# A change to a kernel

A Trainium2 kernel in raw Bass. Each change is traced through the code before it is run; then its result is given, and at the end why.

## The inputs

From the reference program:

~~~python
D_MODEL = 1024
BATCH = 1
SEQ = 1024
DEPTH = 1
POOL_WINDOWS = (2, 4, 8, 16)
POOL_GROUPS = len(POOL_WINDOWS)
POOL_WIDTH = D_MODEL
POOL_GROUP_DIM = POOL_WIDTH // POOL_GROUPS
SSM_EXPAND = 2
SSM_INNER = SSM_EXPAND * D_MODEL
SSM_HEAD_DIM = 64
SSM_HEADS = SSM_INNER // SSM_HEAD_DIM
SSM_GROUPS = 8
SSM_HEADS_PER_GROUP = SSM_HEADS // SSM_GROUPS
SSM_STATE = 128
SSM_CONV = 4
SSM_CHUNK = 128
SSM_CONV_DIM = SSM_INNER + 2 * SSM_GROUPS * SSM_STATE
SSM_NORM_GROUP = SSM_INNER // SSM_GROUPS
N_BRANCHES = 2
SPLITS = (
    POOL_WIDTH,
    POOL_WIDTH + SSM_INNER,
    POOL_WIDTH + SSM_INNER + SSM_CONV_DIM,
    POOL_WIDTH + SSM_INNER + SSM_CONV_DIM + SSM_HEADS,
    POOL_WIDTH + SSM_INNER + SSM_CONV_DIM + SSM_HEADS + D_MODEL,
)
IN_COLS = POOL_WIDTH + SSM_INNER + SSM_CONV_DIM + SSM_HEADS + N_BRANCHES * D_MODEL
PEER_HEADS = 8
PEER_KEYS = 128
PEER_EXPERTS = PEER_KEYS * PEER_KEYS
PEER_QUERY = 256
PEER_HALF = PEER_QUERY // 2
PEER_TOPK = 16
def setup_inputs(seed: int = 0) -> dict:
    key = jax.random.key(seed)
    ks = jax.random.split(key, 20)
    f32 = jnp.float32
    nrm = lambda k, shape, scale: jax.random.normal(k, shape, f32) * scale
    dt0 = jnp.exp(jax.random.uniform(ks[6], (DEPTH, SSM_HEADS), f32)
                  * (math.log(0.1) - math.log(0.001)) + math.log(0.001))
    return {
        "x": nrm(ks[0], (BATCH, SEQ, D_MODEL), 1.0),
        "w_in": nrm(ks[1], (DEPTH, D_MODEL, IN_COLS), D_MODEL ** -0.5),
        "pool_w": nrm(ks[2], (DEPTH, POOL_GROUPS, POOL_GROUP_DIM, POOL_GROUP_DIM), POOL_GROUP_DIM ** -0.5),
        "pool_scale": 1.0 + nrm(ks[3], (DEPTH, POOL_WIDTH), 0.02),
        "conv_w": nrm(ks[4], (DEPTH, SSM_CONV, SSM_CONV_DIM), SSM_CONV ** -0.5),
        "conv_b": nrm(ks[5], (DEPTH, SSM_CONV_DIM), 0.02),
        "dt_bias": dt0 + jnp.log(-jnp.expm1(-dt0)),
        "a_log": jnp.log(jax.random.uniform(ks[7], (DEPTH, SSM_HEADS), f32, 1.0, 16.0)),
        "d_skip": 1.0 + nrm(ks[8], (DEPTH, SSM_HEADS), 0.02),
        "ssm_norm_w": 1.0 + nrm(ks[9], (DEPTH, SSM_INNER), 0.02),
        "ssm_out": nrm(ks[10], (DEPTH, SSM_INNER, D_MODEL), SSM_INNER ** -0.5),
        "w_out": nrm(ks[11], (DEPTH, D_MODEL, D_MODEL), D_MODEL ** -0.5 * DN_BETA),
        "ln1_g": 1.0 + nrm(ks[12], (DEPTH, D_MODEL), 0.02),
        "ln1_b": nrm(ks[13], (DEPTH, D_MODEL), 0.02),
        "w_q": nrm(ks[14], (DEPTH, D_MODEL, PEER_HEADS * PEER_QUERY), D_MODEL ** -0.5),
        "sub_keys": nrm(ks[15], (DEPTH, 2, PEER_KEYS, PEER_HALF), PEER_HALF ** -0.5),
        "expert_u": nrm(ks[16], (DEPTH, PEER_EXPERTS, D_MODEL), D_MODEL ** -0.5),
        "expert_v": nrm(ks[17], (DEPTH, PEER_EXPERTS, D_MODEL), DN_BETA),
        "ln2_g": 1.0 + nrm(ks[18], (DEPTH, D_MODEL), 0.02),
        "ln2_b": nrm(ks[19], (DEPTH, D_MODEL), 0.02),
    }
def setup_inputs(seed=0):
    import zlib
    import numpy as np
    out = dict(_drawn_inputs(seed))
    spreads = {}
    factors = {'pool_scale': 3.237, 'd_skip': 3.517, 'ssm_norm_w': 2.791, 'ln2_g': 2.907, 'ln2_b': 2.842}
    for name, (base, spread) in spreads.items():
        noise = np.random.default_rng([zlib.crc32(name.encode()), seed]).standard_normal(out[name].shape)
        drawn = base * np.exp(spread * noise) if base else spread * noise
        out[name] = __import__('jax').numpy.asarray(drawn.astype(out[name].dtype))
    for name, factor in factors.items():
        out[name] = (out[name] * factor).astype(out[name].dtype)
    return out
~~~

## The kernel

This version passes the check below. Parts that the changes do not touch are left out, as marked.

~~~python
from contextlib import ExitStack
import concourse.bass as bass
from concourse import mybir
ALU = mybir.AluOpType
ACT = mybir.ActivationFunctionType
AX = mybir.AxisListType
F32 = mybir.dt.float32
I32 = mybir.dt.int32
U32 = mybir.dt.uint32
BF16 = mybir.dt.bfloat16
ds = bass.ds
P = 128
SEQ = 1024
D = 1024
KD = D // P
T = 256
NT = T // P
CHUNK = (1, 1, 2, 2, 2)
# ... lines 19 to 25 left out
HD = 64
GROUPS = 8
HG = HEADS // GROUPS
GW = HG * HD
TAPS = 4
PH = 8
KEYS = 128
# ... lines 33 to 42 left out
LOWEST = -3.4028234663852886e38
RING = 4
AJ = 4
BA, BC, BW, BD = 8 * AJ, 12, 4, 8
BLOCKS = BA + BC + BW + BD
MA, MC, MW, MD = 12, 8, 4, 8
TA, TW, TD = 12, 4, 8
ROWS = 12
DIAGS = 8
HALF = P // 2
LEAD = 28
PAIRED = 800
GROUP = 4
LEAD2 = 7
WIDE = 10
AHEAD = 5
TILE = PH * TOPK
PAIRS = TILES * TILE
WIDTHS = ((128, 28, 16, 42, 24), (40, 6, 6, 12, 12), (88, 16, 10, 34, 32), (124, 26, 16, 40, 38), (128, 28, 16, 42, 42))
EARLY = 24
BEGIN = [EARLY + sum(map(sum, WIDTHS[1:c])) - (0 if c else sum(WIDTHS[0])) for c in range(NC)]
END = EARLY + sum(map(sum, WIDTHS[1:]))
PA, PC, PW, PD = 32, 7, 16, 42
ATC = AJ * PA
ATW = ATC + 4 * PC
ATD = ATW + PW
EDGES = (0, ATC, ATW, ATD, ATD + PD, ATD + 2 * PD)
def step(c, off):
    stage = max(n for n in range(5) if EDGES[n] <= max(off, 0))
    length = EDGES[stage + 1] - EDGES[stage]
    return BEGIN[c] + sum(WIDTHS[c][:stage]) + (off - EDGES[stage]) * WIDTHS[c][stage] // length
def position(p):
    c = max(c for c in range(NC) if BEGIN[c] <= p)
    at = p - BEGIN[c]
    for stage, width in enumerate(WIDTHS[c]):
        if at < width:
            return c, EDGES[stage] + at * (EDGES[stage + 1] - EDGES[stage]) // width
        at -= width
def step_of_v(q):
    if q >= PAIRED:
        return q + LEAD2
    return min(q + LEAD, PAIRED)
DECAYS = (7, 8, 10, 11)
CONV = (0, 1, 3, 4)
FILL = 3
def made_main(c, m):
    if CHUNK[c] == NT:
        return True
    if m < AJ * MA:
        return m % MA not in DECAYS[2:]
    return not AJ * MA + MC + 2 <= m < AJ * MA + MC + 4
def made_turn(c, m):
    if m < AJ * TA:
        return not (c < FILL and m % TA in CONV or CHUNK[c] < NT and m % TA in (6, 9))
    return CHUNK[c] == NT or not AJ * TA + 2 <= m < AJ * TA + 4
def ordinals(made, n):
    table, total = [], 0
    for c in range(NC):
        table.append([])
        for m in range(n):
            table[c].append(total)
            total += made(c, m)
    return table + [[total]]
MAIN_AT = ordinals(made_main, AJ * MA + MC + MW + MD)
TURN_AT = ordinals(made_turn, AJ * TA + TW + TD)
def where(q):
    tile = q // TILE
    c = max(c for c in range(NC) if FIRST[c] <= tile)
    return c, tile - FIRST[c], q // TOPK - FIRST[c] * PH
def share_of_pe(p):
    if p >= END:
        return 0.6
    c, off = position(p)
    if off < ATC:
        return SHARES[c][0] if off % PA >= 19 else 0.0
    if off < ATW:
        return 0.0
    if off < ATD:
        return SHARES[c][1]
    return SHARES[c][2] if off < ATD + 30 else SHARES[c][3]
SHARES = ((0.0, 0.0, 0.0, 0.0), (0.3, 0.7, 1.0, 1.0), (0.3, 0.7, 1.0, 1.0), (0.8, 0.8, 1.0, 1.0), (0.8, 0.8, 1.0, 1.0))
def assign_rows():
    on_pe, due = [], 0.0
    for q in range(PAIRS):
        due += share_of_pe(step_of_v(q))
# ... lines 128 to 135 left out
    for p in range(PAIRED + 1):
        steps = [(0, p)] if p < PAIRED else []
        while at < PAIRED and step_of_v(at) == p:
            steps.append((1, at))
            at += 1
        for table, q in steps:
# ... lines 142 to 176 left out
    used, place_of, before, entry = {}, [], [], {}
# ... lines 178 to 200 left out
def build(nc, x, xt, wblocks, wdt, poolw, pscale, convw, convb, dtb, alog, dskip, normw,
          ln1g, ln1b, ln2g, ln2b, subkt, eu, ev, euv, out):
    with ExitStack() as ctx:
# ... lines 204 to 215 left out
        xT = sb("xT", [P, KD, T])
# ... lines 217 to 261 left out
        xd, xdd = (scr[:, a * 2 * GW:(a + 1) * 2 * GW].rearrange("p (b n) -> p b n", b=2) for a in range(2))
        yt1, yt2 = sb("yt1", [P, GW]), sb("yt2", [P, GW])
# ... lines 264 to 302 left out
        both = [ring[r][:, :, :].rearrange("p k n -> p (k n)") for r in range(RING)]
        both += [late[:, 0:2 * D], late[:, 2 * D:4 * D], early[:, :], merged[:, :, :].rearrange("p k t -> p (k t)"), zy[:, :],
                 xT[:, :, :].rearrange("p k t -> p (k t)")]
# ... lines 306 to 317 left out
        block_done = sem("block_done")
# ... lines 319 to 321 left out
        main_free = sem("main_free")
# ... lines 323 to 350 left out
        BANKS = 2
# ... lines 352 to 373 left out
        def emptied(eng, c, m):
            eng.wait_ge(main_free, mains(c, m) + BANKS)
# ... lines 376 to 397 left out
        def _(sp):
            def load_blocks(c, b):
                for r in range(RING):
                    sp.wait_ge(block_done, c * BLOCKS + b + r + 1)
# ... lines 402 to 405 left out
            def load_constants():
                for dst_, src in ((wdt_s[:, :, :], wdt), (dtb_s[:, :], dtb.to_broadcast([P, HEADS])),
# ... lines 408 to 411 left out
                    sp.dma_start(dst_, src).then_inc(const_dma, 16)
            def load_xt(c):
                sp.dma_start(xT[:, :, 0:CHUNK[c] * P], xt[:, :, ds(FIRST[c] * P, CHUNK[c] * P)]).then_inc(xt_ready, 16)
            def superchunk(c):
# ... lines 416 to 432 left out
                sp.wait_ge(block_done, c * BLOCKS + BA + BC + RING)
# ... lines 434 to 444 left out
        def _(pool):
# ... lines 446 to 478 left out
            for n, (q, _, _) in enumerate(BOTH):
                (c, _, u), k = where(q), q % TOPK
                r = n % BOTHS
                if n == 0:
                    pool.wait_ge(block_done, NC * BLOCKS + RING)
# ... lines 484 to 497 left out
        def _(pe):
# ... lines 499 to 501 left out
            def bank(c, m, n):
                pe.wait_ge(main_free, mains(c, m + n) + 1)
                return main[mains(c, m + n) % BANKS]
# ... lines 505 to 507 left out
            def channels(c, dst_, w, src):
                tc = CHUNK[c] * P
                for ct in range(2):
                    for k in range(KD):
                        last = pe.matmul(dst_[:, ct * tc:(ct + 1) * tc], w[:, k, ct * P:(ct + 1) * P], src[:, k, 0:tc],
                                         start=(k == 0), stop=(k == KD - 1))
                return last
            def tokens(c, dst_, w, src):
                for t in range(CHUNK[c]):
                    for k in range(KD):
                        last = pe.matmul(dst_[:, t * 256:(t + 1) * 256], src[:, k, t * P:(t + 1) * P], w[:, k, :],
                                         start=(k == 0), stop=(k == KD - 1))
                return last
            def dt_product(c):
                pe.wait_ge(xt_ready, (c + 1) * 16)
                pe.wait_ge(st_used, scans(c, 0, 0) + STATE)
                for t in range(CHUNK[c]):
                    for k in range(KD):
                        last = pe.matmul(stbank[:, 256 + t * HEADS:256 + (t + 1) * HEADS], xT[:, k, t * P:(t + 1) * P],
# ... lines 527 to 533 left out
            def scan_scores(c, j, s):
                t, gg = s // 2, s % 2
                lbank = bank(c, j * MA, DECAYS[s])
                pe.matmul(lbank[:, :], ident_short[:, :], mask4, start=True, stop=False,
                          skip_group_check=True)
                for h in range(HG):
                    last = pe.matmul(lbank[:, h * P:(h + 1) * P],
                                     adtc[:, t, gg * HG + h:gg * HG + h + 1].to_broadcast([P, P]), upper[:, :],
                                     start=False, stop=(h == HG - 1), skip_group_check=True)
                last.then_inc(l_ready, 1)
            def scan_outputs(c, j, s):
# ... lines 545 to 552 left out
                pe.matmul(ybank[:, GW:2 * GW], CT[:, gg, t * P:(t + 1) * P],
                          state[:, ds(j * 2 * GW + gg * GW, GW)], start=True, stop=False, skip_group_check=True)
# ... lines 555 to 563 left out
                pe.matmul(stbank[:, 0:GW], btok[:, t, gg * P:(gg + 1) * P], xdd[:, s % 2, :],
# ... lines 565 to 591 left out
            def until(p):
                nonlocal at
                while at < PAIRS and step_of_v(at) < p:
                    if ON_PE[at]:
                        sum_row(at)
                    at += 1
            def ahead(c, j):
                return 2 if j and CHUNK[c] == NT else 0
            def block_ahead(c, j, n):
                if n >= ahead(c, j):
                    return
                channels(c, bank(c, j * MA, n), block_in(c, j * (8 // RING), n), xT).then_inc(block_done, 1)
            def front_a1(c, j, blocks):
                o = place(c, j * PA)
                tc = CHUNK[c] * P
                for n in blocks:
                    until(o((0, 2, 4, 6, 9, 13, 16)[n]))
                    if n < ahead(c, j):
                        continue
                    w = block_in(c, j * (8 // RING), n)
                    dst_ = bank(c, j * MA, n)
                    (tokens if n == 6 else channels)(c, dst_, w, xT).then_inc(block_done, 1)
                    if n >= 3 and c >= FILL:
                        convolve(c, j, n - 3)
                    if n == 4:
                        pe.wait_ge(pw_ready, (c * AJ + j + 1) * 16)
                        pe.wait_ge(pool_done, c * AJ + j + 1)
                        dst_ = turn_bank(c, j * TA, 2)
                        for ct in range(2):
                            for k in range(2):
                                last = pe.matmul(dst_[:, ct * tc:(ct + 1) * tc], pw[:, k, ct * P:(ct + 1) * P],
                                                 pooled[:, k, 0:tc], start=(k == 0), stop=(k == 1))
                        last.then_inc(turn_ready, 1)
            def front_a2(c, j):
                o = place(c, j * PA)
                nt = CHUNK[c]
                until(o(19))
                if c >= FILL:
                    unturned(pe, c, j * TA + 2)
                else:
                    pe.wait_ge(conv_out, (c * AJ + j) * 4 + 2)
                for t in range(nt):
                    dst_ = turn_bank(c, j * TA, 5 + t)
                    for ct in range(4):
                        last = pe.transpose(dst_[:, ct * P:(ct + 1) * P], xs[:, ct, t * P:(t + 1) * P], ident[:, :])
                    last.then_inc(turn_ready, 1)
                if c >= FILL:
                    unturned(pe, c, j * TA + 5)
                else:
                    pe.wait_ge(conv_out, (c * AJ + j) * 4 + 4)
                dst_ = turn_bank(c, j * TA, 7)
                for t in range(nt):
                    for ct in range(2):
                        last = pe.transpose(dst_[:, t * 256 + ct * P:t * 256 + (ct + 1) * P],
                                            BT[:, ct, t * P:(t + 1) * P], ident[:, :])
                last.then_inc(turn_ready, 1)
                for t in range(nt):
                    dst_ = turn_bank(c, j * TA, 8 + t)
                    for gg in range(2):
                        last = pe.matmul(dst_[:, gg * P:(gg + 1) * P], BT[:, gg, t * P:(t + 1) * P],
                                         CT[:, gg, t * P:(t + 1) * P], start=True, stop=True)
                    last.then_inc(turn_ready, 1)
                pe.wait_ge(adtc_ready, c * AJ + j + 1)
                unturned(pe, c, j * TA + 8)
                scan_scores(c, j, 0)
                for s in range(2 * nt):
                    if s < 2 * nt - 1:
                        scan_scores(c, j, s + 1)
                    if j + 1 < AJ and s >= 2:
                        block_ahead(c, j + 1, s - 2)
                    until(o((22, 25, 28, 30)[s]))
                    if c and j == 0 and s == 0:
                        pe.wait_ge(row_free, number(0, BEGIN[c] - 1))
                    scan_outputs(c, j, s)
                    if s == 0:
                        w = block_in(c, j * (8 // RING), 7)
                        tokens(c, bank(c, j * MA, 9), w, xT).then_inc(block_done, 1)
            def front_a3(c, j):
                until(step(c, (j + 1) * PA + 3))
                pe.wait_ge(yn_ready, c * AJ + j + 1)
                for gg in range(2):
                    dst_ = turn_bank(c, j * TA, 10 + gg)
                    for ct in range(2):
                        for t in range(CHUNK[c]):
                            last = pe.transpose(dst_[:, (ct * CHUNK[c] + t) * P:(ct * CHUNK[c] + t + 1) * P],
                                                yg[:, t, gg * GW + ct * P:gg * GW + (ct + 1) * P], ident[:, :])
                    last.then_inc(turn_ready, 1)
            def front_pair(c, q):
                o = place(c, ATC + q * PC)
                until(o(0))
                w = block_in(c, BA // RING, 3 * q)
                dst_ = bank(c, AJ * MA, 2 * q)
                channels(c, dst_, w, xT).then_inc(block_done, 1)
                if q == 0:
                    front_a3(c, AJ - 1)
                    unturned(pe, c, AJ * TA)
                until(o(3))
                lo, hi = block_in(c, BA // RING, 3 * q + 1), block_in(c, BA // RING, 3 * q + 2)
                dst_ = bank(c, AJ * MA, 2 * q + 1)
                tc = CHUNK[c] * P
                for ct in range(2):
                    for k in range(2 * KD):
                        last = pe.matmul(dst_[:, ct * tc:(ct + 1) * tc], (lo, hi)[k // KD][:, k % KD, ct * P:(ct + 1) * P],
                                         yT[:, k, 0:tc], start=(k == 0), stop=(k == 2 * KD - 1))
                last.then_inc(block_done, 2)
            def front_w(c):
                o = place(c, ATW)
                pe.wait_ge(pair_merged, (c + 1) * 4)
                for t in range(CHUNK[c]):
                    for half in range(2):
                        until(o(4 * t + 2 * half))
                        dst_ = bank(c, AJ * MA + MC, 2 * t + half)
                        for n in range(2):
                            w = block_in(c, (BA + BC) // RING, 2 * half + n)
                            for k in range(KD):
                                last = pe.matmul(dst_[:, n * 256:(n + 1) * 256], merged[:, k, t * P:(t + 1) * P], w[:, k, :],
                                                 start=(k == 0), stop=(k == KD - 1))
                        last.then_inc(w_made, 1)
                    if t == CHUNK[c] - 1:
                        pe.wait_ge(w_made, 2 * FIRST[c + 1])
                        pe.sem_inc(block_done, BW)
# ... lines 713 to 725 left out
            def front_d(c):
                def query(i, hh):
                    w = block_in(c, (BA + BC + BW) // RING + i, hh)
                    dst_ = bank(c, AJ * MA + MC + MW + i * 4, hh)
                    channels(c, dst_, w, hT).then_inc(block_done, 1)
                def score(i, hh):
                    emptied(pe, c, AJ * MA + MC + MW + i * 4 + hh + 1)
# ... lines 733 to 742 left out
                query(0, 0)
                until(o(2))
                if c + 1 < NC:
                    dt_sums(c + 1)
                score(0, 0)
                until(o(4))
                query(0, 1)
                until(o(6))
                query(0, 2)
                until(o(8))
                score(0, 1)
                until(o(10))
                query(0, 3)
                until(o(12))
                score(0, 2)
                until(o(15))
                score(0, 3)
                for p in range(16, PD - 8, 2):
                    until(o(p))
                o = place(c, ATD + PD)
                until(o(-8))
                query(1, 0)
                until(o(-6))
                query(1, 1)
                until(o(-4))
                score(1, 0)
                until(o(-3))
                query(1, 2)
                until(o(-1))
                score(1, 1)
                until(o(1))
                query(1, 3)
                until(o(4))
                score(1, 2)
                until(o(8))
                score(1, 3)
                until(o(PD))
            pe.sem_inc(block_done, RING)
            pe.sem_inc(turn_ready, TURNED)
# ... lines 782 to 788 stand in the diff
                        pe.wait_ge(const_dma, 16 * NCONST)
                        pe.wait_ge(const_made, 11)
                        pe.wait_ge(dve_ready, 1)
                        dt_product(0)
                        front_a1(c, j, range(2, 3))
# ... lines 794 to 800 stand in the diff
                front_w(c)
                front_d(c)
            until(PAIRS + LEAD2)
        @block.scalar
        def _(act):
            def filled(c, blocks, m):
                act.wait_ge(block_done, c * BLOCKS + blocks + RING)
                return main[mains(c, m) % BANKS]
            def turned(c, m, n):
                act.wait_ge(turn_ready, turns(c, m + n) + 1 + TURNED)
                return turn[turns(c, m + n) % BANKS]
            def silu_conv(c, j, n):
                tc = CHUNK[c] * P
                dst_ = (xs[:, 0:2, 0:tc], xs[:, 2:4, 0:tc], BT[:, :, 0:tc], CT[:, :, 0:tc])[n]
                if c < FILL:
                    act.wait_ge(conv_sum, (c * AJ + j) * 4 + n + 1)
                    for ct in range(2):
                        last = act.activation(dst_[:, ct, :], dst_[:, ct, :], ACT.Silu,
                                              bias=cbias[:, ds(j * 8 + n * 2 + ct, 1)])
                    last.then_inc(conv_out, 1)
                    return
                src = turned(c, j * TA, CONV[n])
                for ct in range(2):
                    last = act.activation(dst_[:, ct, :], src[:, ct * tc:(ct + 1) * tc], ACT.Silu,
                                          bias=cbias[:, ds(j * 8 + n * 2 + ct, 1)])
                last.then_inc(turn_free, 1)
            def conv_weights(c, j, n):
                if c < FILL:
                    return
                for ct in range(2):
                    for k in range(TAPS):
                        last = act.activation(cdiag[:, ct, k, :], ident[:, :], ACT.Copy,
                                              scale=cw[:, ds(j * 8 + n * 2 + ct, 1), k:k + 1].rearrange("p a b -> p (a b)"))
                last.then_inc(conv_raw, 1)
            def raw_conv(c, j, n):
                tc = CHUNK[c] * P
                src = filled(c, j * 8 + n + 3, j * MA + n + 2)[:, 0:2 * tc].rearrange("p (a t) -> p a t", a=2)
                tail = ctail[:, ds(j * 8 + n * 2, 2), :]
                last = act.copy(craw[:, n % 2, :, 3:3 + tc], src)
                if c < FILL:
                    for ct in range(2):
                        last = act.activation(conv_tile(n)[:, ct, 0:tc], src[:, ct, :], ACT.Copy,
# ... lines 843 to 896 left out
            def until(p):
                nonlocal at
                for o in range(at, p):
                    for n, (_, first, begin, _) in enumerate(BANKED):
                        if not first and o == begin - SETTLE + 1:
                            bank_h(n)
                    g, k = divmod(o - 18, TOPK)
                    if k == 0 and 0 <= g < PAIRED // TOPK - 1:
                        gelu(g * TOPK, TOPK)
                    if o < PAIRED:
                        if 0 <= o + AHEAD - LEAD and ON_PE[o + AHEAD - LEAD]:
                            diagonal(o + AHEAD - LEAD)
                    elif o == PAIRED:
                        gelu(PAIRED - TOPK, TOPK)
                        for q in range(PAIRED + AHEAD - LEAD, PAIRED):
                            if ON_PE[q]:
                                diagonal(q)
                    else:
                        if o % GROUP == 0 and o <= PAIRS:
                            gelu(o - GROUP, GROUP)
                        if PAIRED <= o + 1 - LEAD2 < PAIRS and ON_PE[o + 1 - LEAD2]:
                            diagonal(o + 1 - LEAD2)
                    for t in range(TILES):
                        if o == step_of_v((t + 1) * TILE - 1) + 4:
                            tile_std(t)
                        if o == step_of_v((t + 1) * TILE - 1) + 9:
                            tile_out(t)
                at = max(at, p)
            def front_a1(c, j):
                o = place(c, j * PA)
                until(o(2))
                tc = CHUNK[c] * P
                src = filled(c, j * 8 + 1, j * MA)[:, 0:2 * tc].rearrange("p (a t) -> p a t", a=2)
                tail = ptail[:, ds(j * 2, 2), :]
                if c and j == 0:
                    act.wait_ge(row_free, guests_done(c - 1, False, 0, GUESTS))
                    if guests_done(c - 1, True, 0, GUESTS):
                        act.wait_ge(row_free_pe, guests_done(c - 1, True, 0, GUESTS))
                act.copy(praw[:, :, HALO:HALO + tc], src).then_inc(main_free, 1)
                act.copy(praw[:, :, 0:HALO], tail)
                act.drain()
                act.copy(tail, praw[:, :, tc:tc + HALO]).then_inc(pool_raw, 1)
# ... lines 939 to 944 stand in the diff
                until(o(6))
                raw_conv(c, j, 0)
# ... lines 947 to 954 stand in the diff
                conv_weights(c, j, 1)
            def silu_z(c, j, g):
                nt = CHUNK[c]
                src = filled(c, j * 8 + 7 + g, j * MA + 6 + 3 * g)[:, 0:nt * GW].rearrange("p (t n) -> p t n", t=nt)
                act.activation(zs[:, 0:nt, g * GW:(g + 1) * GW], src, ACT.Silu).then_inc(main_free, 1)
            def front_a2(c, j):
                o = place(c, j * PA)
                nt, tc = CHUNK[c], CHUNK[c] * P
                until(o(12))
                raw_conv(c, j, 2)
                silu_conv(c, j, 1)
                conv_weights(c, j, 2)
                src = turned(c, j * TA, 2)
                for ct in range(2):
                    last = act.activation(asb[:, ct, 0:tc], src[:, ct * tc:(ct + 1) * tc], ACT.Copy,
                                          scale=psc[:, ds(j * 2 + ct, 1)])
                last.then_inc(turn_free, 1)
                until(o(15))
                raw_conv(c, j, 3)
                silu_conv(c, j, 2)
                conv_weights(c, j, 3)
                for ct in range(4):
                    last = act.activation(ddiag[:, ct, :], ident[:, :], ACT.Copy, scale=dsk[:, ds(j * 4 + ct, 1)])
                last.then_inc(ddiag_ready, 1)
                until(o(18))
                silu_z(c, j, 0)
                silu_conv(c, j, 3)
                for t in range(nt):
                    act.copy(xtok[:, t, :], turned(c, j * TA, 5 + t)[:, :]).then_inc(turn_free, 1)
                act.copy(btok[:, 0:nt, :], turned(c, j * TA, 7)[:, 0:nt * 256].rearrange("p (t n) -> p t n", t=nt)
                         ).then_inc(turn_free, 1)
                until(o(20))
                for t in range(nt):
                    act.copy(cbs[:, 2 * t:2 * t + 2, :],
                             turned(c, j * TA, 8 + t)[:, 0:2 * P].rearrange("p (g l) -> p g l", g=2)).then_inc(turn_free, 1)
            def decays(c, j, s):
                n = scans(c, j, s)
                act.wait_ge(l_ready, n + 1)
                act.wait_ge(m_done, n + 1)
                t, gg = s // 2, s % 2
                lbank = main[mains(c, j * MA + DECAYS[s]) % BANKS]
                for h in range(HG):
                    last = act.activation(lexp[:, s % 2, h, :], lbank[:, h * P:(h + 1) * P], ACT.Exp,
                                          bias=nacum[:, ds(t * HEADS + j * 2 * HG + gg * HG + h, 1)])
                last.then_inc(main_free, 1)
            def front_a3(c, j):
                o = place(c, j * PA)
                steps = 2 * CHUNK[c]
# ... lines 1003 to 1009 stand in the diff
                    act.wait_ge(gated, scans(c, j, s) + 1)
                    act.activation(yT[:, j * 4 + s, 0:GW], yg[:, s // 2, (s % 2) * GW:(s % 2 + 1) * GW], ACT.Square,
                                   accum_out=rms[:, s:s + 1])
                act.drain()
                act.activation(rms[:, 0:steps], rms[:, 0:steps], ACT.Sqrt, bias=eps[:, :], scale=1.0 / GW
                               ).then_inc(rms_sqrt, 1)
                act.wait_ge(rms_rstd, c * AJ + j + 1)
                for s in range(steps):
                    y = yg[:, s // 2, (s % 2) * GW:(s % 2 + 1) * GW]
                    last = act.activation(y, y, ACT.Copy, scale=rmsr[:, s:s + 1])
                last.then_inc(yn_ready, 1)
            def turned_y(c, j):
                tc = CHUNK[c] * P
                for gg in range(2):
                    src = turned(c, j * TA, 10 + gg)
                    for ct in range(2):
                        k = j * 4 + gg * 2 + ct
                        last = act.activation(yT[:, ds(k, 1), 0:tc], src[:, ct * tc:(ct + 1) * tc].unsqueeze(1), ACT.Copy,
                                              scale=nw[:, ds(k, 1)])
                    last.then_inc(turn_free, 1)
            def front_pair(c, q):
                o = place(c, ATC + q * PC)
                until(o(2))
                if q >= 2:
                    act.wait_ge(pair_merged, c * 4 + q - 1)
                n = 2 * CHUNK[c] * P
                flat = lexp[:, q % 2, :, :].rearrange("p a b -> p (a b)")[:, 0:n]
                act.activation(flat, filled(c, BA + 3 * q + 1, AJ * MA + 2 * q)[:, 0:n], ACT.Sigmoid).then_inc(main_free, 1)
                if q == 0:
                    turned_y(c, AJ - 1)
                until(o(5))
                flat = mm[:, q % 2, :, :].rearrange("p a b -> p (a b)")[:, 0:n]
                act.copy(flat, filled(c, BA + 3 * q + 3, AJ * MA + 2 * q + 1)[:, 0:n]).then_inc(main_free, 1)
            def front_w(c):
                o = place(c, ATW)
                if c >= 2:
                    act.wait_ge(row_free, number(0, FIRST[c - 1] * TILE - 1))
                for t in range(CHUNK[c]):
                    for half in range(2):
                        until(o(3 + 4 * t + half))
                        act.wait_ge(w_made, 2 * (FIRST[c] + t) + half + 1)
                        src = main[mains(c, AJ * MA + MC + 2 * t + half) % BANKS]
                        act.copy(hb[c % 2][:, t, half * 512:(half + 1) * 512], src[:, :]).then_inc(main_free, 1)
# ... lines 1053 to 1055 left out
                for t in range(CHUNK[c]):
                    until(o((12, 15)[t]))
                    for half in range(2):
                        src = turned(c, AJ * TA, 2 * t + half)[:, :].rearrange("p (k l) -> p k l", k=4)
                        act.copy(hT[:, 4 * half:4 * half + 4, t * P:(t + 1) * P], src).then_inc(turn_free, 1)
            def front_d(c):
                def query(i, hh):
                    tc = CHUNK[c] * P
                    src = filled(c, BA + BC + BW + i * 4 + hh + 1, AJ * MA + MC + MW + i * 4 + hh
                                 )[:, 0:2 * tc].rearrange("p (a t) -> p a t", a=2)
                    act.copy(qT[:, hh % 2, :, 0:tc], src).then_inc(main_free, 1)
                def score(i, hh):
                    n = 2 * CHUNK[c]
                    src = turned(c, AJ * TA + TW + i * 4, hh)[:, 0:n * KEYS].rearrange("p (a n) -> p a n", a=n)
                    act.wait_ge(topk_done, c * PH + i * 4 + hh + 1)
                    act.copy(ssb[:, hh % 2, 0:n, :], src).then_inc(turn_free, 1)
# ... lines 1072 to 1126 left out
            for c in range(NC):
                for j in range(AJ):
                    front_a1(c, j)
# ... lines 1130 to 1138 left out
        def _(dve):
            def front_dt(c):
                nt = CHUNK[c]
                nth = nt * HEADS
                v, e, u, l, dt, ad, na, de = (a[:, 0:nth] for a in (dtv, dte, dtu, dtl, dt_, adt, nacum, dst))
                dve.wait_ge(dt_proj, c + 1)
                dve.tensor_tensor(v.rearrange("p (t h) -> p t h", t=nt),
                                  stbank[:, 256:256 + nth].rearrange("p (t h) -> p t h", t=nt),
                                  dtb_s[:, :].unsqueeze(1).to_broadcast([P, nt, HEADS]), ALU.add)
# ... lines 1148 to 1168 left out
                dve.tensor_tensor(ad.rearrange("p (t h) -> p t h", t=nt), dt.rearrange("p (t h) -> p t h", t=nt),
                                  a_s[:, :].unsqueeze(1).to_broadcast([P, nt, HEADS]), ALU.mult).then_inc(adt_ready, 1)
# ... lines 1171 to 1179 left out
            def pooling(c, j, first):
# ... lines 1181 to 1185 left out
                src, dst_, reach = praw, psa, 1
                for w in range(j + 1):
                    lo = 2 * reach - 1
                    dve.tensor_tensor(dst_[:, :, lo:E], src[:, :, lo:E], src[:, :, lo - reach:E - reach], ALU.add)
                    dve.drain()
                    if w < j:
                        src, dst_, reach = dst_, (psb if dst_ is psa else psa), 2 * reach
# ... lines 1193 to 1218 left out
                last.then_inc(conv_sum, 1)
                yield
            def merge_pool(c, j):
                unturned(dve, c, j * TA + 3)
                tc = CHUNK[c] * P
                dve.tensor_tensor(merged[:, ds(j * 2, 2), 0:tc], asb[:, :, 0:tc], gps[:, :, 0:tc], ALU.mult)
                for t in range(CHUNK[c]):
                    last = dve.tensor_copy(adtc[:, t, :], adt[:, ds(t * HEADS + j * 2 * HG, 2 * HG)])
                last.then_inc(adtc_ready, 1)
                yield
            def scan_pre(c, j, s):
                t, gg = s // 2, s % 2
                n = scans(c, j, s)
                xv = xtok[:, t, gg * GW:(gg + 1) * GW].rearrange("p (h d) -> p h d", h=HG)
                dve.tensor_tensor(xd[:, s % 2, :].rearrange("p (h d) -> p h d", h=HG), xv,
                                  spread(heads(dt_, t, j, gg), HD), ALU.mult)
                dve.tensor_tensor(xdd[:, s % 2, :].rearrange("p (h d) -> p h d", h=HG), xv,
                                  spread(heads(dst, t, j, gg), HD), ALU.mult)
                yield
                emptied(dve, c, j * MA + DECAYS[s] + 1)
                dve.tensor_tensor(mm[:, s % 2, :, :], lexp[:, s % 2, :, :],
                                  cbs[:, s, :].unsqueeze(1).to_broadcast([P, HG, P]), ALU.mult).then_inc(m_done, 1)
                yield
            def scan_post(c, j, s):
                t, gg = s // 2, s % 2
                n = scans(c, j, s)
                y3 = yt1[:, :].rearrange("p (h d) -> p h d", h=HG)
                dve.drain()
                st = state[:, ds(j * 2 * GW + gg * GW, GW)]
                dve.wait_ge(y_ready, n + 1)
                dve.tensor_tensor(y3, ybank[:, GW:2 * GW].rearrange("p (h d) -> p h d", h=HG),
                                  spread(heads(eacum, t, j, gg), HD), ALU.mult)
                dve.tensor_tensor(st.rearrange("p (h d) -> p h d", h=HG), st.rearrange("p (h d) -> p h d", h=HG),
                                  spread(heads(cdec, t, j, gg), HD), ALU.mult)
                dve.drain()
                dve.tensor_tensor(yt1[:, :], yt1[:, :], ybank[:, 0:GW], ALU.add).then_inc(y_free, 1)
                dve.wait_ge(st_ready, n + 1)
                dve.tensor_tensor(st, st, stbank[:, 0:GW], ALU.add).then_inc(st_used, 1)
                yield
                dve.drain()
                y = yg[:, t, gg * GW:(gg + 1) * GW]
                if s == 1:
                    emptied(dve, c, j * MA + 10)
                dve.tensor_tensor(y, yt1[:, :], zs[:, t, gg * GW:(gg + 1) * GW], ALU.mult).then_inc(gated, 1)
                yield
            def rms_scale(c, j):
                steps = 2 * CHUNK[c]
                yield
                dve.wait_ge(rms_sqrt, c * AJ + j + 1)
                dve.reciprocal(rmsr[:, 0:steps], rms[:, 0:steps]).then_inc(rms_rstd, 1)
                yield
            def scan(c, j):
                unturned(dve, c, j * TA + 8)
                yield from scan_pre(c, j, 0)
                steps = 2 * CHUNK[c]
                for s in range(steps):
                    if s < steps - 1:
                        yield from scan_pre(c, j, s + 1)
                    yield from scan_post(c, j, s)
                yield from rms_scale(c, j)
            def front_pair(c, q):
                tc = CHUNK[c] * P
                g, m = (a[:, q % 2, :, :].rearrange("p a b -> p (a b)")[:, 0:2 * tc].rearrange("p (a t) -> p a t", a=2)
                        for a in (lexp, mm))
                dst_ = merged[:, 2 * q:2 * q + 2, 0:tc]
                emptied(dve, c, AJ * MA + 2 * q + 2)
                dve.tensor_tensor(m, m, g, ALU.mult)
                dve.drain()
                dve.tensor_tensor(dst_, dst_, m, ALU.add).then_inc(pair_merged, 1)
                yield
            def front_w(c):
                for t in range(CHUNK[c]):
                    emptied(dve, c, AJ * MA + MC + 2 * t + 2)
                    if t == 0:
                        dve.wait_ge(xres_ready, (c + 1) * 48)
                    h = hb[c % 2][:, t, :]
                    dve.scalar_tensor_tensor(out=h, in0=xres[:, t, :], scalar=ALPHA, in1=h, op0=ALU.mult, op1=ALU.add)
                    dve.drain()
                    yield
                    for a in range(2):
                        dve.bn_stats(stats[:, t, a, :], h[:, a * 512:(a + 1) * 512])
                    dve.drain()
                    dve.bn_aggr(mv[:, t, :], stats[:, t, :, :])
                    dve.drain()
                    dve.tensor_scalar(lstd[:, t:t + 1], mv[:, t, 1:2], EPS, None, ALU.add).then_inc(ln1_var, 1)
# ... lines 1304 to 1315 left out
            def side_topk(c, i, hh):
                nt = CHUNK[c]
                unturned(dve, c, AJ * TA + TW + i * 4 + hh + 1)
                dve.memset(bsum, 0.0)
                for t in range(nt):
                    u = hh * nt + t
# ... lines 1322 to 1337 left out
            def candidates(c):
# ... lines 1339 to 1344 left out
                src, dst_ = chosen[:, :, 0:n_u, :, :], pairs[:, :, 0:n_u, :]
                at = 0
                for along, fixed, lo, n in CANDIDATES:
                    other = src[:, :, :, 1 - along, fixed:fixed + 1].to_broadcast([P, 2, n_u, n])
                    dve.tensor_tensor(dst_[:, :, :, at:at + n], src[:, :, :, along, lo:lo + n], other, ALU.add)
# ... lines 1350 to 1386 left out
            def choose(c, i):
                nt = CHUNK[c]
                n_u = 4 * nt
# ... lines 1390 to 1401 left out
                for t in range(nt):
                    to = ds(t * PH + i * 4, 4)
                    last = dve.tensor_copy(idx[c % 2][:, to, :], self_[:, t:n_u:nt, :])
                    dve.tensor_tensor(gate[c % 2][:, to, :], bex[:, t:n_u:nt, :],
                                      spread(sums.rearrange("p (h t) -> p h t", t=nt)[:, :, t], TOPK), ALU.mult)
# ... lines 1407 to 1509 left out
            def until(p):
                nonlocal at
                for o in range(at, p):
                    pair(o)
                at = max(at, p)
            def weave(p, front, steps):
                nonlocal at
                start, done = at, 0
                for o in range(start, p):
                    pair(o)
                    while done * (p - start) < (o + 1 - start) * steps:
# ... lines 1521 to 1638 left out
~~~

## The check

Each version is built for the chip and then run in the instruction-level simulator with its race detector on. The run must end, and the outputs must be finite and agree with the reference within bounds. A version can fail by a data race, a semaphore race, a deadlock, NaN or inf, wrong values, a read of memory that it has not written, or a refusal by the build. The simulator fills memory that was never written with NaN and refuses most reads of bytes that still belong to an earlier tile.

## Change 1, to the kernel above

~~~diff
--- before.py
+++ after.py
@@ -782,7 +782,7 @@
             pe.wait_ge(xt_ready, 16)
             for c in range(NC):
                 for j in range(AJ):
-                    front_a1(c, j, range(3 if j else 2))
+                    front_a1(c, j, range(2))
                     if j:
                         front_a3(c, j - 1)
                     if c == 0 and j == 0:
@@ -794,7 +794,7 @@
                         dt_sums(0)
                         front_a1(c, j, range(3, 7))
                     else:
-                        front_a1(c, j, range(3 if j else 2, 7))
+                        front_a1(c, j, range(2, 7))
                     front_a2(c, j)
                 for q in range(4):
                     front_pair(c, q)
@@ -939,6 +939,9 @@
                 until(o(4))
                 src = filled(c, j * 8 + 2, j * MA + 1)[:, 0:2 * tc].rearrange("p (a t) -> p a t", a=2)
                 act.activation(gps[:, :, 0:tc], src, ACT.Sigmoid).then_inc(main_free, 1)
+                if j:
+                    until(o(5))
+                    turned_y(c, j - 1)
                 if c == 0 and j == 0:
                     front_dt(0, 0)
                     front_dt(0, 1)
@@ -947,8 +950,6 @@
                 if c == 0 and j == 0:
                     front_dt(0, 2)
                 conv_weights(c, j, 0)
-                if j:
-                    turned_y(c, j - 1)
                 until(o(9))
                 raw_conv(c, j, 1)
                 silu_conv(c, j, 0)
@@ -1003,7 +1004,7 @@
                 for s in range(steps):
                     until(o((20, 21, 23, 26)[s]))
                     decays(c, j, s)
-                    if s == 1:
+                    if s == min(2, steps - 1):
                         silu_z(c, j, 1)
                 until(o(30))
                 for s in range(steps):
~~~

### Trace

1. Hunks in order.
- PE main loop, first call: for j > 0, `front_a1` before `front_a3(c, j - 1)` shrinks from blocks 0..2 to 0..1.
- PE main loop, second call: block 2 (main slot m2) now follows the turn slots 10 and 11 of j-1.
- Scalar `front_a1`: `until(o(5)); turned_y(c, j - 1)` now sits after the Sigmoid into `gps` and before `raw_conv(c, j, 0)`. It reads turn banks, writes `yT` and increments `turn_free`.
- The old `turned_y` call after `conv_weights(c, j, 0)` is removed.
- Scalar `front_a3`: `silu_z(c, j, 1)` (reads slot m9, writes `zs`, increments `main_free`) moves from after decay s=1 to after s = min(2, steps-1).

2. Can the PE reorder block? For j > 0 PE makes m0 and m1, then `front_a3`, which waits `yn_ready >= c*AJ + j`. The scalar engine raises that at the end of its own `front_a3(j-1)`, before its `front_a1(j)`. In the single-tile chunks blocks 0 and 1 need only older slots freed. In a CHUNK 2 superchunk they are already made by `block_ahead`. No cycle appears here.

3. Can the scalar engine now stall in `turned_y`? It needs `turn_ready` for turn slots 10 and 11 of j-1. PE makes these before block 2, and the scalar engine has released m0 and m1 by then. `raw_conv(0)` needs block 2, which PE issues next. The next turn slots, from j, follow 10 and 11 on both sides. The two engines move together, so this closes. The turn-bank claim lines are left out.

4. Do the `yT` bytes clash? `turned_y(j-1)` writes `yT` rows (j-1)*4..+3. The Square scratch of `front_a3(j)` uses rows j*4+s. The rows differ, so it closes.

5. The `main_free` count. `bank` waits `main_free >= mains + 1`, and `emptied(m)` waits `mains + BANKS` with BANKS = 2. The wait pair implies a start value of 2, so claiming slot k means k-1 releases, taken to be slots 0..k-2. That reading holds only when releases follow slot order.

6. Chunks 0 and 1 have CHUNK = 1, so steps = 2 and min(2, 1) = 1. `silu_z` stays after s=1, and nothing changes there.

7. Chunk 2 has CHUNK = 2 and steps = 4, with every slot made. The decay slots are `DECAYS = (7, 8, 10, 11)`, and z block 7 is slot m9. Old release order: 7, 8, 9, 10, 11. New order: 7, 8, 10, 9, 11. Relative to j*MA, the releases total 9 after m8, and reach 10 after `decays(2)`, whose release belongs to m10.

8. Does decay 2 hang first? PE's `scan_scores(2)` claims m10, needing 9 releases, which m7 and m8 supply. m9 was claimed at s=0 after m7's release. So `l_ready` arrives and decay 2 runs. `m_done` for earlier scans depends on m7 and m8 only. No hang.

9. Who claims next? PE at s=2 calls `scan_scores(c, j, 3)`: slot m11, needing 10 releases. Decay 2 supplies the tenth while m9 is still unread. `main[mains % BANKS]` has the same parity for m9 and m11, so the mask matmul with `start=True` writes the bank from which `silu_z(c, j, 1)` reads `filled(..., j*MA + 9)`.

10. Does another path order them? Before `scan_scores(3)`, PE has passed `scan_outputs(1)`, which consumes scan 1's `mm` and needs scan 0's y results. DVE's `scan_pre(2)` waits `emptied(m11)`, which is 11 releases and does cover `silu_z`, but it comes after `scan_post(0)` and on PE first feeds `scan_outputs(2)`. PE reaches that after `scan_scores(3)`. Some waits of `scan_outputs` are left out, but its scan 1 inputs precede the z read. The rows in `until(o(25))` use diagonals made five steps ahead, before the z read too. Nothing printed orders the pair.

11. Is `zs` safe for DVE? `scan_post(1)` waits `emptied(m10)`, now satisfiable by decay 2's release, but `scan_pre(2)` stands ahead of it on DVE and waits for 11. That covers the z write, so it closes.

12. Weight of findings. The Trainium skill's PSUM page states that TensorE writing and ScalarE reading one bank and quadrant at once is a collision. The count that kept m11 off m9 is met one release early in every CHUNK 2 superchunk, first at c=2, j=0. The turn reordering looks sound and no deadlock precedes it. Forecast: a data race on the main PSUM bank between `scan_scores(3)` and `silu_z(c, j, 1)`.

Verdict before the run: it fails with a data race (chance of passing: 5 in 100).

### Result

The version failed with a data race.

~~~text
PsumBankConflict: PSUM bank conflict (core 0): PE WRITE(main1) and the earlier Activation READ(main1) both use PSUM bank 1, partitions 0-31, and nothing orders them: the earlier instruction is Activation instruction #661 and engine PE is only synchronized with Activation instructions through #660.
Prior Instruction I-19821 : ACT Activation wait:S[block_done]>=124 out=[dt.float32@zy_set+256:[[2048, 128], [512, 2], [1, 256]]] in=[dt.float32@main1_set:[[512, 128], [1, 512]], 0, 1, 0] func=ActivationFunctionType.Silu  update:S[main_free]++1
Current Instruction I-10921 :  PE Matmult wait:S[main_free]>=128 out=[dt.float32@main1_set:[[512, 128], [1, 512]]] in=[dt.bfloat16@mask_short_set:[[128, 128], [0, 4], [1, 128]], dt.bfloat16@ident_short_set:[[128, 128], [1, 128]]] start_tensor_calc=True stop_tensor_calc=False tile_size=(128, 128) tile_position=(0, 0) 
~~~

## Trying a fix

Step 9 found this fault. PE waits main_free >= 128, which is mains(2, 11) + 1, and decay 2 (likely through #660) supplies that count. `silu_z`, #661, with block_done >= 124, still reads m9 in main1. The claim of m11 has to wait for one release more, 129.

~~~diff
--- before.py
+++ after.py
@@ -534,4 +534,6 @@
             def scan_scores(c, j, s):
                 t, gg = s // 2, s % 2
+                if s == 3:
+                    emptied(pe, c, j * MA + DECAYS[s])
                 lbank = bank(c, j * MA, DECAYS[s])
                 pe.matmul(lbank[:, :], ident_short[:, :], mask4, start=True, stop=False,
~~~

For m11 the wait becomes mains + 2, all releases through m10, so `silu_z` has read main1 before the mask matmul. Decay 2 and `silu_z` need only scores 2, an earlier `m_done` and block 7, all supplied before this wait, so no cycle appears. The claim of m12 asks the same 11 releases, and `scan_pre(2)` already covers `zs`. The left-out claim lines and the moved `turned_y` remain the risk, since later chunks have not yet run. Chance of passing: 88 in 100.

The patched version passed the check.

The run confirms that the wait for 129 closes the reported pair and that no deadlock or second fault follows in the simulator; the patched version was not run on a chip. The patch cures the fault and keeps every line of the change. The overlap of scores 3 with `silu_z(c, j, 1)` that it removes is the fault itself, since both use main1. `emptied(dve, c, j * MA + 10)` has the same slip in two-tile superchunks, where `scan_pre(2)` covers it. That #660 is decay 2 stays a reading.

## Why change 1 failed

A claim by release count needs the counted releases to include that of the bank's previous user. With the smaller count in `bank`, that is sure only if releases follow slot order. This comes from `bank` and `emptied`, which wait for a number and name no slot. Before the change, `if s == 1:` put the z read ahead of decay 2, so releases followed slot order and the smaller count was enough.

A run on the chip could also go wrong. The skill's PSUM page says a TensorE write meeting a ScalarE read in one bank and quadrant raises an error and spoils data, and the matmul may overwrite unread z values (not run).

The trace in hindsight. The forecast of the trace was right. Steps 7 and 9 decided it, and their release orders recount correctly. The message confirms chunk 2, j=0 and the mask matmul as the writer.

Step 5's starting value is inferred from the wait pair, as the increment is not printed. Steps 2, 3 and 10 lean partly on left-out lines: the scalar loop, the turn-bank claim, the waits in `scan_outputs` and the diagonals.

The message settles step 10's doubt: PE was synchronized only through #660. The patched version leaves the moved `turned_y` and PE block 2 in place and passes, which supports steps 2 to 4 in the simulator.

To carry over. When a change moves a read that releases a rotating PSUM slot, list the releases in their new order against the slot numbers. Where no other wait orders the pair, a count semaphore protects a bank only if the release that meets the wait comes no earlier than that of the bank's previous user.
